# A change to a kernel

A Trainium2 kernel in raw Bass. Each change is traced through the code before it is run; then its result is given, and at the end why.

## The inputs

From the reference program:

~~~python
D_MODEL = 1024
BATCH = 1
SEQ = 256
DEPTH = 4
CTX_LEN = 256
GRID_W = 64
N_MIXERS = 3
EPS = 1e-6
NA_HEADS = 16
NA_HEAD_DIM = D_MODEL // NA_HEADS
NA_KH = 8
NA_KW = 16
NA_SCALE = NA_HEAD_DIM ** -0.5
RET_HEADS = 4
RET_QK_DIM = D_MODEL // RET_HEADS
RET_V_DIM = 2 * D_MODEL // RET_HEADS
RET_CHUNK = 128
ROPE_BASE = 10000.0
CONV_WIDTH = 31
FFN_HIDDEN = 2816
FFN_CONV_WIDTH = 3
N_NA_LAYERS = (DEPTH + 2) // 3
N_RET_LAYERS = (DEPTH + 1) // 3
N_CONV_LAYERS = DEPTH // 3
kernel_name = 'hybrid_na_retnet_conformer_dit'
F32 = jnp.float32
_drawn_inputs = setup_inputs
def setup_inputs(seed: int = 0) -> dict:
    key = jax.random.key(seed)
    ks = iter(jax.random.split(key, 48))
    D = D_MODEL
    def nrm(shape, scale):
        return jax.random.normal(next(ks), shape, F32) * scale
    base_logit = jnp.log(jnp.power(2.0, 5.0 + jnp.arange(RET_HEADS, dtype=F32)) - 1.0)
    return {
        'x': nrm((BATCH, SEQ, D), 1.0),
        'c': nrm((BATCH, D), 1.0),
        'ctx': nrm((BATCH, CTX_LEN, D), 1.0),
        'c_ctx': nrm((D,), 1.0),
        'ada_w': nrm((DEPTH, D, 6 * D), D ** -0.5),
        'ada_b': nrm((DEPTH, 6 * D), 0.02),
        'norm_mix': 1.0 + nrm((DEPTH, D), 0.1),
        'norm_ffn': 1.0 + nrm((DEPTH, D), 0.1),
        'na_w_qkv': nrm((N_NA_LAYERS, D, 3 * D), D ** -0.5),
        'na_w_o': nrm((N_NA_LAYERS, D, D), D ** -0.5),
        'na_q_gain': 1.0 + nrm((N_NA_LAYERS, NA_HEAD_DIM), 0.1),
        'na_k_gain': 1.0 + nrm((N_NA_LAYERS, NA_HEAD_DIM), 0.1),
        'na_rpb': nrm((N_NA_LAYERS, NA_HEADS, 2 * NA_KH - 1, 2 * NA_KW - 1), 0.1),
        'ret_w_q': nrm((N_RET_LAYERS, D, RET_HEADS * RET_QK_DIM), D ** -0.5),
        'ret_w_k': nrm((N_RET_LAYERS, D, RET_HEADS * RET_QK_DIM), D ** -0.5),
        'ret_w_v': nrm((N_RET_LAYERS, D, RET_HEADS * RET_V_DIM), D ** -0.5),
        'ret_w_g': nrm((N_RET_LAYERS, D, RET_HEADS * RET_V_DIM), D ** -0.5),
        'ret_w_o': nrm((N_RET_LAYERS, RET_HEADS * RET_V_DIM, D), (RET_HEADS * RET_V_DIM) ** -0.5),
        'ret_gn_gain': 1.0 + nrm((N_RET_LAYERS, RET_HEADS * RET_V_DIM), 0.1),
        'ret_decay_logit': base_logit + nrm((N_RET_LAYERS, 2, RET_HEADS), 0.1),
        'cv_w_pw1': nrm((N_CONV_LAYERS, D, 2 * D), D ** -0.5),
        'cv_b_pw1': nrm((N_CONV_LAYERS, 2 * D), 0.02),
        'cv_w_dw': nrm((N_CONV_LAYERS, CONV_WIDTH, D), CONV_WIDTH ** -0.5),
        'cv_b_dw': nrm((N_CONV_LAYERS, D), 0.02),
        'cv_ln_g': 1.0 + nrm((N_CONV_LAYERS, D), 0.1),
        'cv_ln_b': nrm((N_CONV_LAYERS, D), 0.02),
        'cv_w_pw2': nrm((N_CONV_LAYERS, D, D), D ** -0.5),
        'cv_b_pw2': nrm((N_CONV_LAYERS, D), 0.02),
        'ffn_w_up': nrm((DEPTH, D, 2 * FFN_HIDDEN), D ** -0.5),
        'ffn_w_dw': nrm((DEPTH, FFN_CONV_WIDTH, FFN_HIDDEN), FFN_CONV_WIDTH ** -0.5),
        'ffn_b_dw': nrm((DEPTH, FFN_HIDDEN), 0.02),
        'ffn_w_down': nrm((DEPTH, FFN_HIDDEN, D), FFN_HIDDEN ** -0.5),
    }
def setup_inputs(seed=0):
    import zlib
    import numpy as np
    out = dict(_drawn_inputs(seed))
    spreads = {}
    factors = {'na_q_gain': 4.091,
     'na_k_gain': 4.361,
     'na_rpb': 8.0,
     'cv_b_pw1': 8.0,
     'cv_b_dw': 8.0,
     'cv_ln_b': 8.0,
     'cv_b_pw2': 6.909,
     'ffn_b_dw': 3.375}
    for name, (base, spread) in spreads.items():
        noise = np.random.default_rng([zlib.crc32(name.encode()), seed]).standard_normal(out[name].shape)
        drawn = base * np.exp(spread * noise) if base else spread * noise
        out[name] = __import__('jax').numpy.asarray(drawn.astype(out[name].dtype))
    for name, factor in factors.items():
        out[name] = (out[name] * factor).astype(out[name].dtype)
    return out
~~~

## The kernel

This version passes the check below. Parts that the changes do not touch are left out, as marked.

~~~python
from contextlib import ExitStack
import numpy as np
import concourse.bass as bass
from concourse import mybir
F32 = mybir.dt.float32
F32R = mybir.dt.float32r
ALU = mybir.AluOpType
ACT = mybir.ActivationFunctionType
AX = mybir.AxisListType.X
P = 128
D = 1024
C = D // P
CTX = 256
SEQ = 256
T = CTX + SEQ
TB = T // P
# ... lines 17 to 19 left out
ALL = slice(0, T)
# ... lines 21 to 32 left out
RET_VC = 2 * D // P
# ... lines 34 to 41 left out
DOWN = (8, 8, 6)
SLOTS = 4
LEAD = 3
GROUP = 8 * P
# ... lines 46 to 49 left out
ADA_QK = 4
ADA_FIRST = ADA_START + ADA_QK
QUAD = P // 4
# ... lines 53 to 58 stand in the diff
HALVED = (0, 2, 1, 1, 1, 2, 1, 0)
V_BANKS = (6, 7, 0, 1), (2, 3, 4, 5)
FAR = 1e30
class Step:
    def __init__(self, first, per=0, i=0):
        self.first, self.per, self.i = first, per, i
        self.slot = first % SLOTS
        self.n = first + per * i
        self.lap = first // SLOTS + (per // SLOTS) * i
    def ahead(self, k):
        return Step(self.first + k, self.per, self.i)
def plan():
    group, tile, ready, cond = 0, 0, 0, 0
    layers = []
    for layer in range(DEPTH):
        p = {"mix": group, "mix_tile": tile, "mix_ready": ready}
# ... lines 75 to 109 left out
        self.last = layer == DEPTH - 1
        self.blocks = (2, 3) if self.last else (0, 1, 2, 3)
        self.units = [(i, par, b) for i in range(C) for b in self.blocks for par in range(2)]
# ... lines 113 to 115 left out
        per = 2 * len(self.blocks)
# ... lines 117 to 127 left out
def bodies(engine, count, unroll=False):
    if unroll:
        yield from range(count)
    else:
        with engine.Fori(0, count) as i:
            yield i
# ... lines 134 to 138 left out
def build(nc, x, ada, weights, ada_in, ada_bias, gain, na_gain, rpb, na_mask, rope, decay, dist, gn_gain,
# ... lines 140 to 142 left out
    with ctx:
        def sb(name, shape, dt=F32):
            return ctx.enter_context(nc.sbuf_tensor(name, shape, dt))
        def sem(name):
            return ctx.enter_context(nc.semaphore(name))
        X = sb("X", [P, C, T])
# ... lines 149 to 154 left out
        hb = sb("hb", [P, 2, T])
        total = sb("total", [P, T])
        square = sb("square", [P, 2, T])
# ... lines 158 to 175 left out
        one = sb("one", [P, P])
        one_head = sb("one_head", [P, P])
        ident = sb("ident", [P, P])
# ... lines 179 to 191 left out
        RETENTION = 2 * C * T + 4 * TB * D + 2 * DIST_W
# ... lines 193 to 195 left out
        _, first_squares = region(("first_skip", [P, 16 * GROUP], F32), ("first_squares", [P, C, T], F32))
# ... lines 197 to 200 left out
        _, cond = region(("cond_in_skip", [P, RETENTION], F32), ("cond", [P, 2, D], F32))
        _, cos_sin = region(("cos_skip", [P, 2 * C * T + 2 * TB * D], F32), ("cos_sin", [P, 2, SEQ], F32))
        QK, V, rel_flat, wide_pT = region(
            ("QK", [P, 2 * C, T], F32), ("V", [P, TB, D], F32), ("rel", [P, CTX + NA_HEADS * 6 * GRID_W], F32),
            ("wide_pT", [P, 2, 2, TB, CTX], F32))
        rel = rel_flat[:, CTX:].rearrange("p (h a k) -> p h a k", h=NA_HEADS, a=6)
        _, narrow_pT = region(
            ("narrow_skip", [P, 2 * C * T + TB * D + CTX + NA_HEADS * 6 * GRID_W + 2 * TB * CTX], F32),
            ("narrow_pT", [P, 2, 2, CTX], F32))
# ... lines 210 to 216 left out
        Yhi, Ylo = region(("Yhi", [P, RET_VC, T], F32R), ("Ylo", [P, RET_VC, T], F32R))
# ... lines 218 to 221 left out
        U, Uhi, Ulo, odd, Wc, glu_s, Dhi, Dlo, w_hi, w_lo, one_d, pooled, products = region(
# ... lines 223 to 227 left out
        bank = [ctx.enter_context(nc.psum_tensor(f"bank{b}", [P, 512], F32)) for b in range(8)]
# ... lines 229 to 242 left out
        x_loaded = sem("x_loaded")
# ... lines 244 to 246 left out
        tile_free = sem("tile_free")
# ... lines 248 to 252 left out
        cols_made = sem("cols_made")
        strips_added = sem("strips_added")
        mod_ready = sem("mod_ready")
        sum_step = sem("sum_step")
# ... lines 257 to 262 stand in the diff
        norm_root = sem("norm_root")
# ... lines 264 to 336 left out
        FREE0 = 4
# ... lines 338 to 349 left out
        def upto(r, tok):
            return 2 * r + 1 if tok == CT or r == 2 * DEPTH - 1 else 2 * r + 2
# ... lines 352 to 418 left out
        def _(pool):
# ... lines 420 to 442 left out
            def pairs_staged(layer):
# ... lines 444 to 448 left out
                for half in range(2):
                    if half:
                        pool.wait_ge(rel_ready, 2 * j + 1)
                    for par in range(2):
                        for a in range(6):
                            at = (j * NA_HEADS + some * half) * RPB_H * RPB_W + (a + 5 - par) * RPB_W - 48
                            src = bass.AP(rpb.tensor, at, [[1, GRID_W], [RPB_H * RPB_W, some], [1, GRID_W]])
                            dst = rel_in[:, :, :].rearrange("p (h a) k -> p h a k", a=6)
# ... lines 457 to 474 left out
                                        ALU.mult).then_inc(narrow_scaled, 1)
# ... lines 476 to 481 stand in the diff
                    pairs_staged(layer)
                    out_tile = p["mix_tile"] + 24
                elif layer % 3 == 1:
                    def add(dst, a0, b0):
# ... lines 486 to 500 left out
                    out_tile = p["mix_tile"] + 48
                else:
# ... lines 503 to 516 left out
                    for c in range(1, 4):
# ... lines 518 to 520 left out
                        g.tensor_tensor(total[:, :], total[:, :], LN_SQUARES[c], ALU.add).then_inc(ln_added, 1)
                    pool.wait_ge(ln_used, 1)
                    out_tile = p["mix_tile"] + 16
# ... lines 524 to 528 left out
                if layer < DEPTH - 1:
                    after_residual(r + 2, p["down_tile"], ALL)
# ... lines 531 to 536 stand in the diff
                return t.matmul(dst, Wlo[:, st.slot, w], hi, start=False, stop=stop)
            def three_moving(dst, st, w, hi, lo, start, stop):
# ... lines 539 to 541 left out
            def tile(index, static, groups, hi, lo, tok, ready=None):
                pe.wait_ge(tile_free, index + 1)
                dst, k, count = bank[static % 4], 0, sum(n for _, n in groups)
                for st, n in groups:
                    pe.wait_ge(lo_split, st.n + 1)
                    for q in range(n):
                        if ready:
                            pe.wait_ge(ready[0], ready[1] + k + 1)
                        last = three(dst[:, tok], st, slice(P * q, P * q + P), hi[:, k, tok], lo[:, k, tok],
                                     k == 0, k == count - 1)
                        k += 1
                    last.then_inc(weights_used, 1)
# ... lines 554 to 591 left out
            def last_halves(index, tiles, groups, hi, lo, r):
# ... lines 593 to 603 left out
                for m in tiles:
                    k = 0
                    for st, n in groups[m]:
                        for q in range(n):
# ... lines 608 to 613 left out
                            k, done = k + 1, done + 1
# ... lines 615 to 624 left out
            def ada_cols(index):
                pe.wait_ge(rows_copied, index + 1)
# ... lines 627 to 629 left out
            def norm_sum(r, tok):
# ... lines 631 to 635 left out
                pe.wait_ge(last_squared, upto(r, tok))
                for b in blocks:
                    last = t.matmul(bank[4][:, 2 * b:2 * b + 2], last_square[:, P * b:P * b + P], one[:, 0:2],
# ... lines 639 to 661 stand in the diff
            def first_tile(step, m, chunks):
# ... lines 663 to 669 left out
            def first_tiles(p, steps):
                pe.wait_ge(tile_free, p["mix_tile"] + 4)
# ... lines 672 to 690 left out
            def tokens_major(first, count, tile0):
                for i, peeled_off in peeled(pe, count // 2):
                    for y in range(2):
                        for b in range(TB):
                            if not peeled_off:
                                pe.wait_ge(tile_free, tile0 + b + 1 + TB * (y - 1) + 2 * TB * i)
                            elif V_BANKS[y][b] < 4:
                                pe.wait_ge(tile_free, tile0 + V_BANKS[y][b] + 1)
                        for quarter in range(4):
                            st = Step(first + 4 * y + quarter, 8, i)
                            pe.wait_ge(lo_split, st.n + 1)
                            for q in range(2):
                                k = 2 * quarter + q
                                for b in range(TB):
                                    tk = slice(P * b, P * b + P)
                                    last = three_moving(bank[V_BANKS[y][b]][:, :], st, slice(512 * q, 512 * q + 512),
                                                        Hhi[:, k, tk], Hlo[:, k, tk], k == 0, k == C - 1)
                            last.then_inc(weights_used, 1)
# ... lines 709 to 730 left out
                            three_tiles(p["mix_tile"], steps[:3], p["mix_ready"], 2 * layer)
# ... lines 732 to 734 left out
                                tile(p["mix_tile"] + k, m, [(steps[m], C)], Hhi, Hlo, tok)
# ... lines 736 to 787 left out
                        pe.wait_ge(tile_free, FREE0 + p["mix_tile"] + 2 * C + TB)
                    if s == 1:
                        pe.wait_ge(tile_free, FREE0 + p["mix_tile"] + 2 * C + 2 * TB)
# ... lines 791 to 802 left out
                    tile(p["mix_tile"] + 24 + m, m, groups[m], Hhi, Hlo, tok)
                if not last_layer:
                    last_halves(p["mix_tile"] + 28, (2, 3), groups[4:], Hhi, Hlo, 1)
            def retention(p):
                for i, first in peeled(pe, 4):
                    if first:
                        three_tiles(p["mix_tile"], [Step(p["mix"] + m) for m in range(3)], p["mix_ready"], 2)
                    for m in range(3 if first else 0, 4):
                        tile(p["mix_tile"] + m + 4 * i, m, [(Step(p["mix"] + m, 4, i), C)], Hhi, Hlo, ALL)
# ... lines 812 to 818 left out
                            pe.wait_ge(tile_free, FREE0 + p["mix_tile"] + (28 if kb == 0 else 29))
# ... lines 820 to 832 left out
                                pe.wait_ge(tile_free, FREE0 + p["mix_tile"] + 32)
# ... lines 834 to 846 left out
                            tile(p["mix_tile"] + 32 + m, m, [(Step(p["g"] + m), C)], Hhi, Hlo, ALL)
                    mix_values(h)
                tile(p["mix_tile"] + 34, 2, [(Step(p["g"] + 2), C)], Hhi, Hlo, ALL)
                pe.wait_ge(gn_done, TB * RET_HEADS)
                for c in range(RET_VC):
                    if c >= 4:
                        pe.wait_ge(ot_copied, c - 3)
                    for b in range(TB):
                        last = t.transpose(bank[4 + c % 4][:, P * b:P * b + P], On[:, b, P * c:P * c + P], ident[:, :])
                    last.then_inc(gn_turned, 1)
# ... lines 857 to 866 stand in the diff
                    steps = [Step(p["mix"] + 2 * c + m) for m in range(2)]
                    if c == 0:
                        three_tiles(p["mix_tile"], steps + [steps[1].ahead(1)], p["mix_ready"], 4)
                    else:
                        for m in range(1 if c == 1 else 0, 2):
                            tile(p["mix_tile"] + 2 * c + m, 2 * c + m, [(steps[m], C)], Hhi, Hlo, ALL)
                def taps_of(c):
# ... lines 874 to 878 left out
                    for n, tap in enumerate(pe_taps):
                        window = slice(tap, tap + CTX)
                        hi, lo = Uhi[:, k, :, window], Ulo[:, k, :, window]
                        dst = bank[6 + k][:, :].rearrange("p (s n) -> p s n", s=2)
# ... lines 883 to 886 left out
                def mean_of(c):
                    pe.wait_ge(taps_summed, c + 1)
                    last = t.matmul(bank[0][:, :], one_d[:, :], Wc[:, c, :], start=c == 0, stop=c == C - 1)
                    if c == C - 1:
                        last.then_inc(ln_stat, 1)
                gated(0)
                for c in range(C):
# ... lines 894 to 906 stand in the diff
                        last = t.matmul(bank[5][:, 2 * b:2 * b + 2], part[:, P * b:P * b + P], one[:, 0:2],
                                        start=n == 0 and b == 0, stop=n == 1 and b == TB - 1)
# ... lines 909 to 911 left out
                t.matmul(bank[4][:, :], one[:, :], diagonal[:, :], start=True, stop=True).then_inc(ln_spread, 1)
                keep_warm(14)
                groups = [[(Step(p["o"] + m), C)] for m in range(C)]
                for i, first in ((0, True), (1, False)):
                    if first:
                        two_tiles(p["mix_tile"] + 16, [Step(p["o"] + m) for m in range(2)], ALL, p["o_ready"])
                    for m in range(2 if first else 0, 4 if first else 2):
                        tile(p["mix_tile"] + 16 + m + 4 * i, m, groups[m if first else 4 + m], Hhi, Hlo, ALL)
                last_halves(p["mix_tile"] + 20, (2, 3), groups[4:], Hhi, Hlo, 5)
            def ffn(layer, p):
                last_layer = layer == DEPTH - 1
                tok = XT if last_layer else ALL
# ... lines 924 to 930 stand in the diff
                        two_tiles(p["up_tile"], steps[:2], tok, p["ffn_ready"])
# ... lines 932 to 936 left out
                groups = [[(Step(p["down"] + 3 * m + q), DOWN[q]) for q in range(3)] for m in range(C)]
# ... lines 938 to 944 left out
            for r in range(2):
                for k in range(C):
                    last = t.matmul(bank[2 * r + k // 4][:, P * (k % 4):P * (k % 4 + 1)],
                                    csilu[:, k, r:r + 1].to_broadcast([P, P]), ident[:, :], start=True, stop=True)
                last.then_inc(cond_spread, 1)
# ... lines 950 to 961 stand in the diff
                    na(layer, p)
# ... lines 963 to 968 left out
        def _(act):
# ... lines 970 to 973 left out
            def split(st):
                st = st.ahead(LEAD)
                if not isinstance(st.n, int) or st.n < n_groups:
                    split_group(st)
# ... lines 978 to 980 left out
            def sum_products(n, per=0, i=0):
                nth = shared_before(n)
                act.wait_ge(cond_scaled, nth + 1 + per * i)
                w = cond_w[:, n % COND_SLOTS, :]
                a.activation(w, w, ACT.Copy, accum_out=cond_sum[:, n % COND_SLOTS, 0:1]).then_inc(cond_summed, 1)
            def reload(n, end, per=0, i=0):
                if n + COND_SLOTS < end:
                    if shared(n):
                        act.wait_ge(cond_summed, shared_before(n) + 1 + per * i)
                    else:
                        act.wait_ge(cond_weighed, weighed(n) + per * i)
                    load_weights(n + COND_SLOTS, per, i)
# ... lines 993 to 1029 left out
            def na(layer, p):
# ... lines 1031 to 1033 left out
                def root_of(k_static, k, tok):
                    act.wait_ge(qk_summed, qk0 + k + 1)
                    a.activation(na_root[:, k_static % 4, tok], bank[4 + k_static % 2][:, tok], ACT.Sqrt,
                                 bias=eps[:, :], scale=1.0 / NA_HD).then_inc(qk_root, 1)
                def evict_v(y):
                    act.wait_ge(weights_used, p["v"] + 4 * y + 4)
                    for b in (2, 3):
                        a.activation(V[:, b, 512 * y:512 * (y + 1)], bank[V_BANKS[y][b]][:, :], ACT.Copy)\
                            .then_inc(v_made, 1)
                if layer:
                    a.preload_act_table(ACT.Sqrt)
                for nth, tok in ((0, ALL), (1, XT if last_layer else ALL)):
                    for i in bodies(act, 2, layer == 0):
                        for m in range(4):
                            k = 8 * nth + m + 4 * i
# ... lines 1049 to 1077 stand in the diff
                    before = n // 4 - (4 if last_layer else 2)
                    if before >= 0:
                        act.wait_ge(attended, h.u0 // 4 + before + 1)
                    a.activation(wide_pT[:, h.parity(i), par, :, P * (b - 2):P * (b - 1)],
                                 bank[4 + n % 2][:, :].rearrange("p (k q) -> p k q", q=P), ACT.Copy)\
                        .then_inc(wide_copied, 1)
# ... lines 1084 to 1096 left out
                for s in range(h.n // 2 + 5):
# ... lines 1098 to 1108 stand in the diff
                    if layer == 0 and m:
                        for n in in_out(m - 1):
                            reload(n, p["cond_end"])
            def retention(p):
                act.wait_ge(weights_used, p["mix"])
# ... lines 1114 to 1116 left out
                a.activation(small[:, 1, :], small[:, 0, :], ACT.Exp, scale=-1.0).then_inc(lg_step, 1)
# ... lines 1118 to 1126 left out
                def decays(h):
                    act.wait_ge(dist_loaded, 16 * (h + 1))
                    for way in range(2):
                        lg = log_gamma[:, RET_HEADS * way + h:RET_HEADS * way + h + 1]
                        a.activation(decay_t[:, way, :], decay_t[:, way, :], ACT.Exp, scale=lg).then_inc(decayed, 1)
                decays(0)
                for h in range(RET_HEADS):
# ... lines 1134 to 1139 stand in the diff
                        split(Step(p["g"]))
# ... lines 1141 to 1144 left out
                for i, first in peeled(act, 4):
                    for m in range(4):
# ... lines 1147 to 1153 stand in the diff
                a.preload_act_table(ACT.Sqrt)
                for m in range(2 * C - 2):
                    split(Step(p["o"] + m))
            def conv(p):
                def diagonals(c):
                    if c >= 2:
                        act.wait_ge(conv_done, c - 1)
                    for n in range(PE_TAPS):
                        a.activation(Dhi[:, c % 2, n, :], ident[:, :], ACT.Identity,
                                     scale=w_hi[:, c, n:n + 1].bitcast(F32))
                        last = a.activation(Dlo[:, c % 2, n, :], ident[:, :], ACT.Identity,
                                            scale=w_lo[:, c, n:n + 1].bitcast(F32))
                    last.then_inc(diag_made, 1)
                a.preload_act_table(ACT.Sigmoid)
# ... lines 1168 to 1174 stand in the diff
                    act.wait_ge(weights_used, steps[1].n + 1)
# ... lines 1176 to 1179 left out
                    act.wait_ge(tile_free, FREE0 + p["mix_tile"] + 2 * c + 1)
                    if c == 0:
                        act.wait_ge(pads_cleared, 6)
                    if c >= 2:
# ... lines 1184 to 1189 stand in the diff
                        window = U[:, k, :, tap:tap + CTX]
# ... lines 1191 to 1253 left out
            act.dma_start(X[:, :, :], x).then_inc(x_loaded, 16)
# ... lines 1255 to 1258 left out
            for r in range(2):
                act.wait_ge(cond_spread, r + 1)
                for k in range(2):
                    last = a.activation(cond[:, r, 512 * k:512 * (k + 1)], bank[2 * r + k][:, :], ACT.Copy)
# ... lines 1263 to 1270 stand in the diff
            for c in range(C):
                for half, hs in halves(ALL):
# ... lines 1273 to 1289 left out
        def _(dve):
# ... lines 1291 to 1295 left out
            def split(st):
                st = st.ahead(LEAD)
                if not isinstance(st.n, int) or st.n < n_groups:
# ... lines 1299 to 1305 stand in the diff
                    cond_store(n - COND_SLOTS, per, i)
                    dve.wait_ge(mod_ready, 4 * ADA_FIRST + n - COND_SLOTS + 1 + per * i)
                w = cond_w[:, slot, :]
                first = weighed(n - 1) if n else 0
# ... lines 1310 to 1316 stand in the diff
                slot, k = n % COND_SLOTS, 4 * ADA_FIRST + n
                earlier = 2 * MODS if k + per >= 2 * MODS else 0
                dve.wait_ge(cond_weighed, weighed(n) + per * i)
                if shared(n):
                    dve.wait_ge(cond_summed, shared_before(n) + 1 + per * i)
# ... lines 1322 to 1433 left out
            def add_half(layer, part):
                def add(m, src, half, hs, done):
                    v.scalar_tensor_tensor(X[:, m, hs], src[:, hs], mod[:, layer % 2, C * (3 * part + 2) + m, half:half + 1],
                                           X[:, m, hs], ALU.mult, ALU.add).then_inc(done, 1)
                return add
            def residual(layer, part, src, m, tok):
# ... lines 1440 to 1442 left out
                last.then_inc(tile_free, 1)
            def projected(layer, part, first, stride, tok, hosted, end=0):
# ... lines 1445 to 1447 left out
                for m in range(whole):
                    st = Step(first + stride * m)
# ... lines 1450 to 1461 stand in the diff
                    for q in range(stride * (C - whole) - 2):
# ... lines 1463 to 1475 stand in the diff
                                .then_inc(tile_free, 1)
                        if hosts:
                            dve.wait_ge(v_made, 2 * y + 2)
                            dve.sem_inc(tile_free, 2)
            def na(layer, p):
# ... lines 1481 to 1483 left out
                for nth, tok in ((0, ALL), (1, XT if last_layer else ALL)):
                    part = 1 - nth
                    def normed(m, k, i, tok):
# ... lines 1487 to 1489 left out
                        v.scalar_tensor_tensor(QK[:, C * part + m + 4 * i, tok], bank[m][:, tok],
                                               qk_gain[:, j, part:part + 1],
                                               na_root[:, m, tok], ALU.mult, ALU.mult).then_inc(tile_free, 1)
                    for i in bodies(dve, 2, layer == 0):
# ... lines 1494 to 1510 stand in the diff
                    keys = CT if b < 2 else ALL
# ... lines 1512 to 1522 left out
                def invert_sums(s):
                    dve.wait_ge(exped, h.u0 + 2 * s + 2)
# ... lines 1525 to 1530 stand in the diff
                            p = prob[(2 * s + par) % 6]
                            v.tensor_scalar(p, p, rinv[:, s % 4, par:par + 1], None, ALU.mult).then_inc(wide_scaled, 1)
                def copy_turned(n):
                    i, par, b = h.units[n]
                    dve.wait_ge(p_turned, h.u0 + n + 1)
                    if n >= 8:
                        dve.wait_ge(attended, n // 4 - 1)
                    v.tensor_copy(narrow_pT[:, par, :, P * b:P * b + P],
                                  bank[4 + n % 2][:, CT].rearrange("p (k q) -> p k q", q=P)).then_inc(narrow_copied, 1)
# ... lines 1540 to 1547 left out
                for s in range(h.n // 2 + 5):
# ... lines 1549 to 1553 left out
                        invert_sums(s - 1)
# ... lines 1555 to 1562 stand in the diff
            def retention(p):
# ... lines 1564 to 1573 left out
                for i in bodies(dve, 4):
                    for k in range(2):
# ... lines 1576 to 1587 left out
                        dve.wait_ge(tile_free, FREE0 + p["mix_tile"] + 2 * k + 2 + 4 * i)
# ... lines 1589 to 1600 left out
                weighted_scores(0)
# ... lines 1602 to 1607 stand in the diff
                    dve.wait_ge(gn_stat, 2 * TB * h + TB)
                    for b in range(TB):
# ... lines 1610 to 1618 left out
                for i, first in peeled(dve, 4):
                    for m in range(4):
                        dve.wait_ge(gate_silu, m + 1 + 4 * i)
# ... lines 1622 to 1628 stand in the diff
                                        ALU.subtract).then_inc(tile_free, 1)
                projected(1, 0, p["o"], 2, ALL, lambda m: ())
            def conv(p):
# ... lines 1632 to 1634 left out
                def add_pe_taps(c):
                    dve.wait_ge(conv_done, c + 1)
                    dve.wait_ge(tap_done, (len(taps) + 1) * (c + 1))
                    v.scalar_tensor_tensor(odd[:, c % 2, :], bank[6 + c % 2][:, :], cvb[:, 2, c:c + 1], odd[:, c % 2, :],
                                           ALU.add, ALU.add).then_inc(pe_taps_in, 1)
                    dve.wait_ge(pe_taps_in, c + 1)
                    dve.wait_ge(pool_added, n_added * (c + 1))
                    v.tensor_tensor(Wc[:, c, :], odd[:, c % 2, :], pooled[:, c % 2, :], ALU.add).then_inc(taps_summed, 1)
# ... lines 1643 to 1647 left out
                for c in range(C):
# ... lines 1649 to 1656 left out
                    dve.wait_ge(tile_free, FREE0 + p["mix_tile"] + 2 * c + 1)
                    dve.sem_inc(tile_free, 1)
                    done = (len(taps) + 1) * c
# ... lines 1660 to 1708 left out
                    dve.wait_ge(tile_free, FREE0 + p["mix_tile"] + 16 + c - 1)
# ... lines 1710 to 1720 left out
                        dve.wait_ge(tile_free, FREE0 + p["mix_tile"] + 16 + c - 1)
# ... lines 1722 to 1726 left out
            def ffn(layer, p):
# ... lines 1728 to 1730 left out
                for i, first in peeled(dve, FC // 2):
                    for m in range(4):
# ... lines 1733 to 1735 left out
                        if m % 2 == 0:
# ... lines 1737 to 1742 left out
                            v.scalar_tensor_tensor(c3[:, :, 1:], u3[:, :, :-1], f[:, 0, 0:1], c3[:, :, 1:],
                                                   ALU.mult, ALU.add).then_inc(ffn_tap, 1)
                            dve.wait_ge(ffn_tap, 2 * FC * layer + 2 * k + 2 + 4 * i)
                            v.scalar_tensor_tensor(c3[:, :, :-1], u3[:, :, 1:], f[:, 0, 2:3], c3[:, :, :-1],
                                                   ALU.mult, ALU.add).then_inc(tile_free, 1)
                            split(st)
                        else:
                            dve.wait_ge(gelu_done, FC * layer + k + 1 + 2 * i)
                            v.tensor_tensor(cv[:, k, tok], cv[:, k, tok], bank[m][:, tok], ALU.mult)\
                                .then_inc(tile_free, 1)
                            split(st)
                            dve.wait_ge(g_hi, FC * layer + k + 1 + 2 * i)
# ... lines 1755 to 1761 stand in the diff
            dve.sem_inc(tile_free, FREE0)
# ... lines 1763 to 1768 stand in the diff
            dve.wait_ge(const_loaded, CONSTS_IN)
# ... lines 1770 to 1773 left out
            dve.wait_ge(norm_rstd, upto(0, ALL))
# ... lines 1775 to 1800 left out
    for layer in range(DEPTH):
# ... lines 1802 to 1876 left out
~~~

## The check

Each version is built for the chip and then run in the instruction-level simulator with its race detector on. The run must end, and the outputs must be finite and agree with the reference within bounds. A version can fail by a data race, a semaphore race, a deadlock, NaN or inf, wrong values, a read of memory that it has not written, or a refusal by the build. The simulator fills memory that was never written with NaN and refuses most reads of bytes that still belong to an earlier tile. The race detector takes semaphore waits and drains, with what follows from them, as order. Queue order serves between TensorE's matmuls and transposes, except in the row-tile case below; on another engine it does not order a compute instruction's write after an earlier compute instruction's read, whatever the distance. It also counts as data races, when nothing orders them, two engines on one PSUM bank and 32-partition quadrant, reads included; two matmuls from different row tiles of one tiling mode into one bank and quadrant; and two Pool instructions in which different Q7 cores both read or both write the same 16 partitions, the cores being counted from each operand's start partition. A wait on an engine's compute instruction covers its earlier compute instructions. Most reads of SBUF or PSUM bytes last written under another tensor's name are refused, padding included.

## Change 1, to the kernel above

~~~diff
--- before.py
+++ after.py
@@ -53,6 +53,8 @@
 COND_SLOTS = 3
 PER_LAP = 3
 IN_V = 8
+V_LATE = 2
+LATE_SPLITS = (5, 9)
 IN_HEADS = 0
 IN_O = ()
 IN_DOWN = ((0, 0, 1, 1) + tuple(range(2, 21)), tuple(g for g in range(20) if g % 4 != 3))
@@ -257,6 +259,8 @@
         last_squared = sem("last_squared")
         first_squared = sem("first_squared")
         first_scaled = sem("first_scaled")
+        first_added = sem("first_added")
+        first_added_too = sem("first_added_too")
         norm_summed = sem("norm_summed")
         ctx_made = sem("ctx_made")
         ctx_added = sem("ctx_added")
@@ -476,6 +480,12 @@
                 pool.wait_ge(p_turned, h.u0 + h.n)
             g.memset(csilu[:, :, :], 0.0).then_inc(c_ready, 1)
             g.memset(eps[:, :], EPS).then_inc(c_ready, 1)
+            for c in range(5, C):
+                pool.wait_ge(first_squared, c + 1)
+                if c > 5:
+                    pool.wait_ge(first_added_too, c - 5)
+                g.tensor_tensor(first_squares[:, c, :], first_squares[:, c - 1, :], first_squares[:, c, :], ALU.add)\
+                    .then_inc(first_added_too, 1)
             for layer, p in enumerate(layers):
                 r = 2 * layer
                 if layer % 3 == 0:
@@ -531,6 +541,9 @@
         @block.tensor
         def _(pe):
             t = nc.tensor
+            def idle_products(count, b=7):
+                for n in range(count):
+                    t.transpose(bank[b][:, 0:P], ident[:, :], ident[:, :])
             def three(dst, st, w, hi, lo, start, stop):
                 t.matmul(dst, Whi[:, st.slot, w], hi, start=start, stop=False)
                 t.matmul(dst, Whi[:, st.slot, w], lo, start=False, stop=False)
@@ -639,23 +652,19 @@
                                     start=False, stop=b == blocks[-1])
                 last.then_inc(norm_summed, streams(tok))
             def first_norm_sum():
-                for c in range(C):
-                    pe.wait_ge(*((first_squared, c + 1) if c < C - 1 else (last_squared, upto(0, ALL))))
+                for n, (done, c) in enumerate(((first_added, 3), (first_added_too, 7))):
+                    pe.wait_ge(done, 3)
                     for b in range(TB):
                         last = t.matmul(bank[4][:, 2 * b:2 * b + 2], first_squares[:, c, P * b:P * b + P], one[:, 0:2],
-                                        start=c == 0 and b == 0, stop=c == C - 1 and b == TB - 1)
+                                        start=n == 0 and b == 0, stop=n == 1 and b == TB - 1)
                 last.then_inc(norm_summed, 2)
-            def warm(count):
-                for n in range(count):
-                    t.matmul(bank[3][:, :], one[:, :], X[:, n, :], start=True, stop=True)
-            def first_slice(nth, warmed=False):
+            def first_slice(nth, idle=0):
                 if nth >= 2:
                     pe.wait_ge(rows_copied, nth)
                 for k in range(C):
                     q = 4 * FIRST_SLICES[nth] + k // 2
                     if k % 2 == 0:
-                        if warmed:
-                            warm(1)
+                        idle_products(idle, 3)
                         pe.wait_ge(first_ada[q], 16)
                     last = ada_product(bank[FIRST_BANKS[nth]], k, ada_raw[:, q, 512 * (k % 2):512 * (k % 2) + 512])
                 last.then_inc(ada_rows_made, 1)
@@ -857,10 +866,10 @@
                 for i, first in peeled(pe, 4):
                     for m in range(3 if first else 0, 4):
                         tile(p["mix_tile"] + 32 + m + 4 * i, m, [(Step(p["g"] + m, 4, i), C)], Hhi, Hlo, ALL)
-                pe.wait_ge(tile_free, FREE0 + p["mix_tile"] + 48)
                 groups = [[(Step(p["o"] + 2 * m), 8), (Step(p["o"] + 2 * m + 1), 8)] for m in range(C)]
                 for m in range(C - 1):
-                    tile(p["mix_tile"] + 48 + m, m, groups[m], Yhi, Ylo, ALL)
+                    tile(p["mix_tile"] + 48 + m, m, groups[m], Yhi, Ylo, ALL,
+                         (tile_free, FREE0 + p["mix_tile"] + 32) if m == 0 else None)
                 last_halves(p["mix_tile"] + 52, (3,), groups[4:], Yhi, Ylo, 3)
             def conv(p):
                 def gated(c):
@@ -894,13 +903,15 @@
                     if c + 1 < C:
                         gated(c + 1)
                     taps_of(c)
-                for c in range(C):
-                    mean_of(c)
                 def keep_warm(count):
                     for n in range(count):
-                        t.matmul(bank[7][:, :], Dhi[:, 0, 0, :], Dhi[:, 0, 0:4, :].rearrange("p n q -> p (n q)"),
+                        t.matmul(bank[2][:, :], Dhi[:, 0, 0, :], Dhi[:, 0, 0:4, :].rearrange("p n q -> p (n q)"),
                                  start=True, stop=True)
-                keep_warm(30)
+                for c in range(C):
+                    if c == C - 1:
+                        keep_warm(16)
+                    mean_of(c)
+                keep_warm(24)
                 for n, (done, part) in enumerate(((ln_added, total), (ln_added_too, root))):
                     pe.wait_ge(done, 3)
                     for b in range(TB):
@@ -924,7 +935,9 @@
                 r = 2 * layer + 1
                 if last_layer:
                     norm_sum(r, tok)
+                    idle_products(8)
                     norm_spread(r, tok)
+                    idle_products(10)
                 for i, first in peeled(pe, FC // 2):
                     steps = [Step(p["up"] + m, 4, i) for m in range(4)]
                     if first and last_layer:
@@ -950,12 +963,12 @@
             first_slice(0)
             ada_cols(0)
             pe.wait_ge(cond_ready, 2)
-            pe.wait_ge(x_loaded, 16)
-            first_slice(1, True)
+            first_slice(1, 3)
             first_norm_sum()
             ada_cols(1)
+            idle_products(4, 3)
             norm_spread(0, ALL)
-            warm(2)
+            idle_products(8, 3)
             pe.wait_ge(const_loaded, CONSTS_IN)
             for layer, p in enumerate(layers):
                 if layer % 3 == 0:
@@ -1049,29 +1062,27 @@
                             st = Step(p["mix"] + 8 * nth + m, 4, i)
                             act.wait_ge(weights_used, st.n + 1)
                             a.activation(na_sq[:, m % 2, tok], bank[m][:, tok], ACT.Square).then_inc(qk_squared, 1)
+                            if m:
+                                root_of(m - 1, k - 1, tok)
                             if layer or st.n:
                                 split(st)
-                            if m:
-                                root_of(m - 1, k - 1, tok)
                         root_of(3, 8 * nth + 3 + 4 * i, tok)
                 if layer == 0:
                     act.wait_ge(ada_used, ADA_QK)
                     for n in range(COND_SLOTS):
                         load_weights(n)
-                for i in bodies(act, 2, layer == 0):
-                    for quarter in range(4):
-                        split(Step(p["v"] + quarter, 4, i))
-                        if layer == 0 and i and quarter == 1:
-                            evict_v(0)
-                        if layer == 0 and quarter + i:
-                            sum_products(quarter + 4 * i - 1)
-                            reload(quarter + 4 * i - 1, p["cond_end"])
+                a.preload_act_table(ACT.Exp)
+                late = V_LATE if layer == 0 else 0
+                for q in range(8 - late):
+                    split(Step(p["v"] + q))
+                    if layer == 0 and q == 5:
+                        evict_v(0)
+                    if layer == 0 and q:
+                        sum_products(q - 1)
+                        reload(q - 1, p["cond_end"])
                 if layer == 0:
                     evict_v(1)
-                    sum_products(IN_V - 1)
-                    reload(IN_V - 1, p["cond_end"])
                 h = Heads(layer)
-                a.preload_act_table(ACT.Exp)
                 def copy_turned(n):
                     i, par, b = h.units[n]
                     act.wait_ge(p_turned, h.u0 + n + 1)
@@ -1098,11 +1109,15 @@
                     for n in (2 * s, 2 * s + 1):
                         if n < h.n:
                             exponentials(n)
+                        if 0 <= n - 6 < h.n and h.units[n - 6][2] >= 2:
+                            copy_turned(n - 6)
                     if 2 * s - 9 in h.ends:
                         out_high(2 * s - 9)
-                    for n in (2 * s - 6, 2 * s - 5):
-                        if 0 <= n < h.n and h.units[n][2] >= 2:
-                            copy_turned(n)
+                    if layer == 0 and s <= late:
+                        sum_products(7 - late + s)
+                        reload(7 - late + s, p["cond_end"])
+                    if s in LATE_SPLITS[:late]:
+                        split(Step(p["v"] + 8 - late + LATE_SPLITS.index(s)))
                 a.preload_act_table(ACT.Sqrt)
                 for m in range(C if last_layer else C - 2):
                     split(Step(p["o"] + m))
@@ -1134,6 +1149,8 @@
                     if h + 1 < RET_HEADS:
                         decays(h + 1)
                     a.preload_act_table(ACT.Sqrt)
+                    if h == 3:
+                        split(Step(p["g"] + 1))
                     act.wait_ge(gn_stat, 2 * TB * (h + 1))
                     a.activation(sd4[:, :], mv[:, :, 1], ACT.Sqrt, bias=eps[:, :]).then_inc(gn_root, 1)
                     if h == 2:
@@ -1147,7 +1164,7 @@
                         st = Step(p["g"] + m, 4, i)
                         act.wait_ge(weights_used, st.n + 1)
                         a.activation(ring[m], bank[m][:, :], ACT.Silu).then_inc(gate_silu, 1)
-                        if not (first and m == 0):
+                        if not (first and m < 2):
                             split(st)
                         act.wait_ge(y_made, m + 1 + 4 * i)
                         a.activation(Yhi[:, m + 4 * i, :], ring[m], ACT.Copy).then_inc(y_hi, 1)
@@ -1168,7 +1185,6 @@
                 act.wait_ge(cos_loaded, 32)
                 a.activation(w_hi[:, :, :], cvf[:, :, pe_first:pe_first + PE_TAPS], ACT.Copy).then_inc(filter_split, 1)
                 act.wait_ge(filter_split, 2)
-                diagonals(0)
                 for c in range(C):
                     k = c % 2
                     steps = [Step(p["mix"] + 2 * c + m) for m in range(2)]
@@ -1184,6 +1200,8 @@
                         act.wait_ge(conv_done, c - 1)
                     a.activation(Uhi[:, k, :, CONV_PAD:CONV_PAD + CTX], U[:, k, :, CONV_PAD:CONV_PAD + CTX],
                                  ACT.Copy).then_inc(u_hi, 1)
+                    if c == 0:
+                        diagonals(0)
                     for m in range(1 if c == 0 else 0, 2):
                         split(steps[m])
                     for n, tap in enumerate(pool_taps):
@@ -1263,8 +1281,8 @@
                 last.then_inc(cond_ready, 1)
             act.wait_ge(x_loaded, 16)
             for c in range(C):
-                last = a.activation(first_squares[:, c, :], X[:, c, :], ACT.Square)
-                last.then_inc(*((first_squared, 1) if c < C - 1 else (last_squared, 2)))
+                a.activation(first_squares[:, c, :], X[:, c, :], ACT.Square).then_inc(first_squared, 1)
+            act.sem_inc(last_squared, 2)
             root_of_norm(0, ALL)
             split(Step(-LEAD))
             split(Step(1 - LEAD))
@@ -1299,7 +1317,7 @@
                     split_group(st)
             mod_slices = mod[:, :, :, :].rearrange("p l c s -> p (l c) s")
             bias_slices = bias_ada[:, :, :].rearrange("p l c -> p (l c)")
-            def weigh(n, spare, per=0, i=0, follows=True):
+            def weigh(n, scratch, per=0, i=0, follows=True):
                 slot = n % COND_SLOTS
                 dve.wait_ge(cond_loaded[slot], 16 * (n // COND_SLOTS + 1) + 16 * (per // COND_SLOTS) * i)
                 if follows:
@@ -1310,7 +1328,7 @@
                 for q, r in enumerate((1,) if shared(n) else (0, 1)):
                     if first + q:
                         dve.wait_ge(cond_weighed, first + q + per * i)
-                    last = v.scalar_tensor_tensor(spare[:, :, :].rearrange("p k t -> p (k t)"), w, 1.0, cond[:, r, :],
+                    last = v.scalar_tensor_tensor(scratch, w, 1.0, cond[:, r, :],
                                                   ALU.mult, ALU.mult, accum_out=cond_sum[:, slot, r:r + 1])
                     last.then_inc(cond_weighed, 1)
             def cond_store(n, per=0, i=0):
@@ -1450,12 +1468,12 @@
                     for q in range(stride - 1):
                         split(st.ahead(q))
                         for n in hosted(stride * m + q):
-                            weigh(n, hb)
+                            weigh(n, hb[:, :, :].rearrange("p k t -> p (k t)"))
                     dve.wait_ge(weights_used, st.ahead(stride - 1).n + 1)
                     residual(layer, part, bank[m % 4], m, tok)
                     split(st.ahead(stride - 1))
                     for n in hosted(stride * m + stride - 1):
-                        weigh(n, hb)
+                        weigh(n, hb[:, :, :].rearrange("p k t -> p (k t)"))
                 if end:
                     cond_flush(end)
                 if whole < C:
@@ -1463,13 +1481,14 @@
                         split(Step(first + stride * whole + q))
                     norm_halves(r, tuple(range(whole, C)), add_half(layer, part),
                                 [Step(first + stride * C - 2 + n) for n in range(2)])
-            def tokens_major(first, count, dst, hosts=False):
+            def tokens_major(first, count, dst, hosts=False, late=0):
                 for i in bodies(dve, count // 2):
                     for y in range(2):
-                        for quarter in range(4):
+                        for quarter in range(4 - late * y):
                             split(Step(first + 4 * y + quarter, 8, i))
                             if hosts:
-                                weigh(4 * y + quarter, hb, follows=4 * y + quarter >= COND_SLOTS)
+                                weigh(4 * y + quarter, hb[:, :, :].rearrange("p k t -> p (k t)"),
+                                      follows=4 * y + quarter >= COND_SLOTS)
                         dve.wait_ge(weights_used, Step(first + 4 * y + 3, 8, i).n + 1)
                         for b in range(2 if hosts else TB):
                             v.tensor_copy(dst[:, b, bass.ts(2 * i + y, 512)], bank[V_BANKS[y][b]][:, :])\
@@ -1494,17 +1513,18 @@
                         n = 2 * nth + i if layer == 0 else ADA_QK
                         for m in range(4):
                             k = 8 * nth + m + 4 * i
-                            if layer or k:
-                                split(Step(p["mix"] + 8 * nth + m, 4, i))
                             if layer == 0 and n < ADA_QK and m == 2:
                                 ada_rows(n)
                             if layer == 0 and n < ADA_QK and m == 3:
                                 ada_store(ADA_START + n)
                             if m:
                                 normed(m - 1, k - 1, i, tok)
+                            if layer or k:
+                                split(Step(p["mix"] + 8 * nth + m, 4, i))
                         normed(3, 8 * nth + 3 + 4 * i, i, tok)
                 dve.wait_ge(rel_ready, 2 * j + 2)
-                tokens_major(p["v"], 2, V, layer == 0)
+                late = V_LATE if layer == 0 else 0
+                tokens_major(p["v"], 2, V, layer == 0, late)
                 h = Heads(layer)
                 def peaks(n):
                     i, par, b = h.units[n]
@@ -1525,6 +1545,7 @@
                     if s >= 4 and h.units[2 * s - 8][2] < 2:
                         dve.wait_ge(narrow_scaled, h.narrow(2 * s - 7))
                     v.reciprocal(rinv[:, s % 4, :], psum_p[:, s % 4, :]).then_inc(inverted, 1)
+                def scale_wide(s):
                     if h.units[2 * s][2] >= 2:
                         dve.wait_ge(inverted, h.u0 // 2 + s + 1)
                         for par in range(2):
@@ -1555,8 +1576,14 @@
                     for n in (2 * s - 6, 2 * s - 5):
                         if 0 <= n < h.n and h.units[n][2] < 2:
                             copy_turned(n)
+                    if 0 < s <= h.n // 2:
+                        scale_wide(s - 1)
                     if 2 * s - 9 in h.ends:
                         out_low(2 * s - 9)
+                    if s < late:
+                        weigh(8 - late + s, narrow_pT[:, :, :, :].rearrange("p a b c -> p (a b c)"))
+                    if s - 1 in LATE_SPLITS[:late]:
+                        split(Step(p["v"] + 8 - late + LATE_SPLITS.index(s - 1)))
                 tok = XT if last_layer else ALL
                 projected(layer, 0, p["o"], 1, tok, in_out if layer == 0 else lambda m: (),
                           0 if layer else IN_V + IN_HEADS + len(IN_O))
@@ -1602,6 +1629,8 @@
                 for h in range(RET_HEADS):
                     if h + 1 < RET_HEADS:
                         weighted_scores(h + 1)
+                    if h == 3:
+                        split(Step(p["g"] + 1))
                     dve.wait_ge(ret_out, 3 * h + 3)
                     for b in range(TB):
                         v.bn_stats(stats[:, b, :], bank[4 + b][:, :]).then_inc(gn_stat, 1)
@@ -1622,7 +1651,7 @@
                         v.scalar_tensor_tensor(ring[m], OT[:, m + 4 * i, :], gn[:, bass.ds(m + 4 * i, 1)],
                                                ring[m], ALU.mult, ALU.mult).then_inc(y_made, 1)
                         dve.wait_ge(y_made, m + 1 + 4 * i)
-                        if not (first and m == 0):
+                        if not (first and m < 2):
                             split(Step(p["g"] + m, 4, i))
                         dve.wait_ge(y_hi, m + 1 + 4 * i)
                         v.tensor_tensor(Ylo[:, m + 4 * i, :], ring[m], Yhi[:, m + 4 * i, :].bitcast(F32),
@@ -1755,7 +1784,7 @@
                             v.tensor_tensor(Glo[:, j, tok], cv[:, k, tok], Ghi[:, j, tok].bitcast(F32), ALU.subtract)\
                                 .then_inc(g_ready, 1)
                         if p["hosts"] and m < PER_LAP:
-                            weigh(p["cond_up"] + m, square, PER_LAP, i, not first)
+                            weigh(p["cond_up"] + m, square[:, :, :].rearrange("p k t -> p (k t)"), PER_LAP, i, not first)
                 projected(layer, 1, p["down"], 3, tok, lambda g: in_down(layer, g))
                 if p["hosts"]:
                     cond_flush(p["cond_end"])
@@ -1763,6 +1792,12 @@
             for s, n in ((g_ready, 2), (rope_step, 1)):
                 dve.sem_inc(s, n)
             dve.wait_ge(first_loaded, 16 * len(FIRST_CONSTS))
+            for c in range(1, 4):
+                dve.wait_ge(first_squared, c + 1)
+                if c > 1:
+                    dve.wait_ge(first_added, c - 1)
+                v.tensor_tensor(first_squares[:, c, :], first_squares[:, c - 1, :], first_squares[:, c, :], ALU.add)\
+                    .then_inc(first_added, 1)
             first_store(0)
             first_store(1)
             invert_root(0, ALL)
~~~

### Trace

1. Hunks in order.
 - Constants `V_LATE = 2`, `LATE_SPLITS = (5, 9)`; new semaphores `first_added`, `first_added_too`.
 - Pool adds `first_squares` 5..7.
 - PE gains `idle_products` (bank 7 or 3). `first_norm_sum` reads chunks 3 and 7. `warm` and the `x_loaded` wait go.
 - Retention: the `+48` wait becomes a per-k `ready`.
 - Conv: `keep_warm` moves to bank 2 and partly before `mean_of(7)`. Last ffn: idle products.
 - ACT: root before split in na, V splits flattened, two late splits and three late sums, `copy_turned` interleaved, `split(g+1)` at h == 3, `diagonals(0)` later, `first_squared` on all chunks, `sem_inc(last_squared, 2)`.
 - DVE: `weigh` takes a scratch AP, normed before split, `late`, `scale_wide`, late weighs into `narrow_pT`, `split(g+1)` at h == 3, first adds.

2. First squares. DVE c=1 waits `first_squared` 2 and reads 0, 1; c=2 waits 3 and `first_added` 1; c=3 waits 4 and 2. The total is 3, and chunk 3 holds 0..3. Pool c=5 waits 6, which covers chunk 4 because all squares are ACT instructions; c=6 waits `first_added_too` 1; c=7 waits 2. PE waits 3 on each semaphore. Chunks 3 and 7 together hold all eight. No chunk is written by both DVE and Pool.

3. Bank 4 flags: start only at n=0, b=0. The Trainium skill's PSUM page says that this clears the bits of the whole bank, so the other column pairs overwrite at n=0 and add at n=1. Stop is at n=1, b=3. Correct.

4. Can the adds block? DVE waits for ACT's squares, which wait `x_loaded` and `cond_spread`. PE issues the spread before `first_slice(0)`. Pool's adds follow its `csilu` and `eps` memsets. No cycle.

5. `last_squared`: is the 2 still given, and in order? `act.sem_inc(last_squared, 2)` stands before `root_of_norm(0, ALL)` on ACT. The only printed wait at that level was PE's, now gone, and PE's data order comes through the two new semaphores. Later waits see the same running total.

6. `idle_products` reads `ident`, already used by the `csilu` spread on PE, so dropping `x_loaded` leaves no read of X there. Bank 3 was read by ACT for `cond` r=1, k=1; `pe.wait_ge(cond_ready, 2)` precedes. The old `warm` used bank 3 in the same slice. `FIRST_BANKS` is left out; the bank matches the old one.

7. Last ffn idle products write bank 7. Its attention readers feed Hhi, for which the o tiles waited. The bank of `norm_spread` is in left-out lines, so nothing is claimed about it; the printed sum is in bank 4.

8. Retention tile 48. `tile` first waits index + 1 = mix+49 = FREE0+mix+45: gate tile 12, the last in bank 0, is freed. For k it waits FREE0+mix+32+k+1, the increment on the Ylo subtraction of chunk k, which itself waits `y_hi`. At k=15 the value is +48, the old wait. Groups o, o+1 = g+16, g+17 are split at g+13, g+14, before the matching Ylo. No cycle.

9. `split(g+1)` at h == 3 makes g+4 in the slot of g. DVE and ACT both do it once, since `first and m < 2` skips it later. PE's tile of g is printed before `mix_values(h)`, so the `ret_out` wait lies after it on DVE. Does the slot write wait for g to be used? `tokens_major` splits with no wait of its own, so any guard sits in the left-out split body.

10. Conv. Bank 2 last held tile 14 (c=7). `taps_of(7)` needs Uhi/Ulo of c=7, made from U after banks 2 and 3 were read. Bank 7 would have met DVE's `add_pe_taps(7)`; bank 2 does not. Dhi slot 0 holds c=6, awaited earlier by the taps; no later diagonal writes it. The mean accumulates in bank 0, which a start in bank 2 does not clear.

11. `diagonals(0)`: PE order is gated(0), gated(1), taps_of(0). ACT at c=0 needs tiles 0 and 1 and DVE's U, none of which need `diag_made`. It closes.

12. na order. At k ACT waits tile k, then the sum of k-1, then splits k+3. Groups through k+2 exist already, which covers the tiles PE can place before that sum. On DVE, `ada_rows` at m=2 now precedes the split of group 5 (i=0); groups 0..4 exist, and that trip's tiles end at 3. At i=1, k=6, groups reach 8 while tiles end at 7.

13. V, layer 0. ACT q=0..5 and DVE 4+2 quarters each split v..v+5, making groups up to v+8. PE needs v+7 at most, so `evict_v(1)` is met. `evict_v(0)` at q=5 equals the old i=1, quarter 1. Late splits: ACT s=5, 9; DVE s-1=5, 9; they make o+1 and o+2. `split(o)` then makes o+3. No gap.

14. Late cond work. DVE weighs 0..5, then 6 at s=0 and 7 at s=1. ACT sums 0..4, then 5, 6, 7 at s=0, 1, 2. Weigh 6 needs reload(3) (q=4) and, through `cond_store(3)`, sum 3. Weigh 7 needs reload(4) and sum 4 (q=5). Sum 6 at ACT s=1 needs weigh 6 at DVE s=0, whose peaks need only scores. Sum 7 at s=2 needs weigh 7 at DVE s=1, after `invert_sums(0)`, which needs exponentials 0 and 1 from ACT s=0. If Pool scales 7 before its head work, DVE's first printed `narrow_scaled` wait is s=4. No cycle.

15. Scratch: `narrow_pT` has 2·2·256 = 1024 = D elements. Offset 8192+4096+256+6144+2048 = 20736, ending at 21760. `cond` begins at 24576 or later, `rel` ends at 18688, `first_squares` ends at 20480. Does it hit live `wide_pT` (18688..22784)? ACT's first wide copy is unit 4, reached at s=5; the scratch is done at s=1. The first real narrow copy is s=3, after `p_turned`, which hangs on Pool's scaling. Nothing reads the scratch data.

16. Head order. ACT copy n-6 follows exponentials n, a unit that itself reuses `prob` slot n%6. `out_high(2s-9)` now follows copies 2s-6 and 2s-5; at s=6 the copies of 6, 7 have `before` = -1, so no `attended` wait. At s=10, unit 14 asks for two groups attended, ended well before. `scale_wide(s-1)` waits `inverted` and is needed by a turn copied at s+2; copies at s concern units 2s-6, 2s-5. Clear.

17. Weighing: no fault follows from the printed lines. The riskiest new access is the weigh scratch in `narrow_pT`, closed by its offsets and by first use at s=3. The remaining doubt is the left-out split guards, Pool order and `norm_spread` bank. A pass is forecast.

Verdict before the run: it passes the check (chance of passing: 79 in 100).

### Result

The version passed the check. It also gave the right result on a Trainium2 chip.

## Why change 1 passed

A near version failed with a data race:

~~~text
PsumBankConflict: PSUM bank conflict (core 0): DVE READ(bank7) and the earlier PE WRITE(bank7) both use PSUM bank 7, partitions 0-31, and nothing orders them: the earlier instruction is PE instruction #41 and engine DVE is only synchronized with PE instructions through #28.
Prior Instruction I-1503 :  PE Matmult out=[dt.float32@bank7_set:[[512, 128], [1, 128]]] in=[dt.float32@ident_set:[[128, 128], [1, 128]], dt.float32@ident_set:[[128, 128], [1, 128]]] start_tensor_calc=True stop_tensor_calc=True is_transpose=True tile_size=(128, 128) tile_position=(0, 0) 
[cut]
~~~

From that version to this one:

~~~diff
--- before.py
+++ after.py
@@ -542,7 +542,7 @@
         def _(pe):
             t = nc.tensor
-            def idle_products(count):
+            def idle_products(count, b=7):
                 for n in range(count):
-                    t.transpose(bank[7][:, 0:P], ident[:, :], ident[:, :])
+                    t.transpose(bank[b][:, 0:P], ident[:, :], ident[:, :])
             def three(dst, st, w, hi, lo, start, stop):
                 t.matmul(dst, Whi[:, st.slot, w], hi, start=start, stop=False)
@@ -665,5 +665,5 @@
                     q = 4 * FIRST_SLICES[nth] + k // 2
                     if k % 2 == 0:
-                        idle_products(idle)
+                        idle_products(idle, 3)
                         pe.wait_ge(first_ada[q], 16)
                     last = ada_product(bank[FIRST_BANKS[nth]], k, ada_raw[:, q, 512 * (k % 2):512 * (k % 2) + 512])
@@ -967,7 +967,7 @@
             first_norm_sum()
             ada_cols(1)
-            idle_products(4)
+            idle_products(4, 3)
             norm_spread(0, ALL)
-            idle_products(8)
+            idle_products(8, 3)
             pe.wait_ge(const_loaded, CONSTS_IN)
             for layer, p in enumerate(layers):
~~~

The easiest place to break is the start of the PE program, where filler transposes write PSUM while other engines still read earlier results. `idle_products(idle, 3)` and the two later calls with `3` put them in bank 3. ACT's read of bank 3, `bank[2 * r + k]` at r=1, k=1, is closed by `pe.wait_ge(cond_ready, 2)` before `first_slice(1, 3)`. The removed `warm` wrote bank 3 in that slice and after `norm_spread(0, ALL)`, and passed; the four fillers before `norm_spread(0, ALL)` are new.

The near version wrote bank 7 there. Its message names a PE transpose of `ident`, instruction #41, against a DVE read of bank 7, with DVE synchronized with PE only through #28. A likely count: 16 spread matmuls, 8 products of slice 0 and 4 instructions of `ada_cols(0)` give 28. Three transposes and two products per pair then make #41 the last filler of the third pair. The DVE read is then likely of the result of `ada_cols(0)`; that body and `ada_product` are left out. PE has no wait for that read before the filler.

The message's rule is one bank and quadrant with nothing ordering the two engines. The Trainium skill's PSUM page says the chip raises an error when two engines access one bank and quadrant at the same time, and does not stall. The default bank 7 remains only in the last ffn.

The trace in hindsight. The forecast was right. Step 6 decided it: bank 3, the `cond_ready` wait, and the same bank in the old `warm`. It did not ask why bank 7 would fail there, so the near fault was closed only indirectly, and step 17 named the `narrow_pT` scratch as the riskiest access instead. No step changes the verdict. Step 14 is one trip early: its s=4 is the argument of `invert_sums`, which the loop calls with `s - 1`, so the first printed `narrow_scaled` wait comes at loop s=5. Recounted: 20736 + 1024 = 21760 for the scratch, FREE0+mix+48 at k=15, groups o+1 and o+2 from the late splits.

The simulator result settles its doubts for this check: `FIRST_BANKS` in step 6, the bank of `norm_spread` in step 7, the slot guard inside the left-out split body in step 9, and the Pool order assumed in step 14. The separate chip run gave right values.

To carry over. When filler matmuls are added or moved to another PSUM bank, list every engine that may still read or write that bank at that point, and find the PE wait that covers each read or write.
